# A hybrid block with RWKV and SSD mixers and gated feed-forward

A Trainium2 kernel in Tile, and a series of changes to it. Each change is traced through the code, then its result is given.

The kernel normalises 256 tokens, projects them with `gemm_a` and `gemm_b`, runs eight RWKV pairs and four SSD groups, adds their outputs into `h`, and ends with a gated feed-forward part and a last norm. Weights and activations of the large products are split into a rounded part and a remainder, so each such product is three matmuls that accumulate in one PSUM bank. The large products use four banks of pool `mm`; transposes, chunk matrices and recurrences use four banks of pool `mx`. The `Side` queue places the recurrence steps between the groups of projection matmuls, so that ScalarE and VectorE work on them while TensorE continues. Dependencies and slot releases follow the tile accesses; instructions passed through `keep_in_program_order` have a fixed order beyond that.

## The inputs

The reference program's inputs, by name, type and shape:

~~~text
x: float32 [1, 256, 2048]
norm1_g: float32 [1, 2048]
w_in: float32 [1, 2048, 11744]
ssd_conv_w: float32 [1, 4, 3072]
ssd_conv_b: float32 [1, 3072]
ssd_dt_bias: float32 [1, 32]
ssd_A_log: float32 [1, 32]
ssd_D: float32 [1, 32]
ssd_norm_g: float32 [1, 2048]
rwkv_mu: float32 [1, 6592]
rwkv_w0: float32 [1, 2048]
rwkv_w2: float32 [1, 96, 2048]
rwkv_a0: float32 [1, 2048]
rwkv_a2: float32 [1, 96, 2048]
rwkv_g2: float32 [1, 256, 2048]
rwkv_k_k: float32 [1, 2048]
rwkv_k_a: float32 [1, 2048]
rwkv_r_k: float32 [1, 2048]
rwkv_gn_w: float32 [1, 2048]
rwkv_gn_b: float32 [1, 2048]
w_out: float32 [1, 4096, 2048]
norm2_g: float32 [1, 2048]
w_gate: float32 [1, 2048, 5632]
w_up: float32 [1, 2048, 5632]
w_down: float32 [1, 5632, 2048]
norm_f_g: float32 [2048]
~~~

## The kernel

This version passes the check below. Parts that the changes do not touch are left out, as marked.

~~~python
import heapq
from collections import deque
from contextlib import ExitStack
import concourse.bass as bass
import concourse.tile as tile
from concourse import mybir
from concourse.masks import make_identity
from concourse._compat import with_exitstack
F32 = mybir.dt.float32
F32R = mybir.dt.float32r
AF = mybir.ActivationFunctionType
ALU = mybir.AluOpType
AX = mybir.AxisListType
P = 128
T = 256
D = 2048
KT = D // P
D_FF = 5632
CXBC = 2048
CDT = 5120
CR = 5152
CK = 7200
CV = 9248
CWD = 11296
CAD = 11392
CGD = 11488
DECAY = 0.6065306597126334
PREP = (1.081, 1.2, 4.2, 5.2, 5.536, 6.756, 8.05, 9.2)
AMATS = (0.132, 1.4, 2.027, 2.231, 2.69, 3.323, 6.493)
INV = (5.002, 6.276, 7.732, 9.62, 9.939, 11.691, 11.849, 12.652, 15.9)
STEPS = (0.667, 2.0, 5.0)
SSD = (0.9, 2.7, 4.842, 6.642, 8.442, 8.924, 10.724, 12.524, 12.657, 16.124)
CHAIN = (0.05, 1.043, 2.306, 3.569, 4.833, 5.933, 7.196, 8.459, 9.08, 11.159, 12.747, 13.38)
class Side:
    def __init__(self):
        self.q = []
        self.clock = 0
        self.n = 0
    def at(self, tick, fn):
        heapq.heappush(self.q, (self.clock + tick, self.n, fn))
        self.n += 1
    def spread(self, fns, t0, t1):
        for i, f in enumerate(fns):
            self.at(t0 + (t1 - t0) * (i + 0.5) / len(fns), f)
    def tick(self):
        self.clock += 1
        while self.q and self.q[0][0] <= self.clock:
            heapq.heappop(self.q)[2]()
    def drain(self):
        while self.q:
            heapq.heappop(self.q)[2]()
@with_exitstack
def tile_hybrid_block(ctx: ExitStack, tc: tile.TileContext, x, norm1_g, w_in, conv_w, conv_b, dt_bias, A_log, D_skip,
# ... lines 54 to 56 left out
    PS = bass.MemoryType.PSUM
# ... lines 58 to 61 left out
    const = ctx.enter_context(tc.tile_pool(name="const", bufs=1))
    big = ctx.enter_context(tc.tile_pool(name="big", bufs=1))
    wpool = ctx.enter_context(tc.tile_pool(name="wpool", bufs=3))
    mm = ctx.enter_context(tc.tile_pool(name="mm", bufs=4, space=PS))
    mx = ctx.enter_context(tc.tile_pool(name="mx", bufs=4, space=PS))
    dram = ctx.enter_context(tc.tile_pool(name="dram", bufs=2, space=bass.MemoryType.DRAM))
    side = Side()
    def mmt(name):
        return mm.tile([P, 2, T], F32, name=name, tag="mm")
    def mxt(name):
        return mx.tile([P, 512], F32, name=name, tag="mx")
    def bc(ap, n):
        return ap.unsqueeze(ap.ndim).broadcast_to(list(ap.shape) + [n])
    h = big.tile([P, 2, D], F32, name="h")
    xv = x.rearrange("(b p) d -> p b d", p=P)
    ident = const.tile([P, P], F32, name="ident")
    make_identity(nc, ident)
    def constcol(val, name):
        t = const.tile([P, 1], F32, name=name)
        nc.vector.memset(t, val)
        return t
    ones = const.tile([P, P], F32, name="ones")
# ... lines 84 to 91 left out
    warm = const.tile([P, 1], F32, name="warm")
    nc.scalar.activation(warm, eps6, AF.Sqrt)
    init_st = ExitStack()
    init = init_st.enter_context(tc.tile_pool(name="init", bufs=1))
    rown = init.tile([16, P], F32, name="rown")
    nc.sync.dma_start(out=rown, in_=norm1_g[0].rearrange("(r c) -> r c", c=P))
    rows = [init.tile([P, P], F32, name=f"rows{i}") for i in range(3)]
    def load_rows(i, r0, vec, n):
        nc.gpsimd.dma_start(out=rows[i][r0:r0 + n], in_=vec.rearrange("(r c) -> r c", c=P))
    nc.vector.memset(rows[1], 0.0)
# ... lines 102 to 115 left out
    trimask = const.tile([P, P], F32, name="trimask")
# ... lines 117 to 119 left out
    mask2 = const.tile([P, 2, 64], F32, name="mask2")
# ... lines 121 to 126 left out
    sel = const.tile([P, 2, P], F32, name="sel")
# ... lines 128 to 133 left out
    bmask = const.tile([P, 4], F32, name="bmask")
    nc.vector.tensor_reduce(bmask, ident[:, 0:64].rearrange("p (b t) -> p b t", t=16), axis=AX.X, op=ALU.add)
    bm2 = const.tile([P, 4], F32, name="bm2")
    nc.vector.tensor_reduce(bm2, ident[:, 64:128].rearrange("p (b t) -> p b t", t=16), axis=AX.X, op=ALU.add)
    nc.vector.tensor_tensor(bmask, bmask, bm2, ALU.add)
    pmask = const.tile([P, 2], F32, name="pmask")
    nc.vector.tensor_tensor(pmask, bmask[:, 0:2], bmask[:, 2:4], ALU.add)
    hmask = const.tile([P, 2], F32, name="hmask")
    nc.vector.tensor_tensor(hmask, bmask[:, 0:4:2], bmask[:, 1:4:2], ALU.add)
    msk16 = const.tile([P, 32], F32, name="msk16")
    nc.vector.memset(msk16, 0.0)
    nc.vector.tensor_copy(msk16[:, 0:16], pmask[:, 1:2].broadcast_to([P, 16]))
    smask = const.tile([P, 8, 64], mybir.dt.bfloat16, name="smask")
    nc.vector.memset(smask, 1.0)
    nc.vector.memset(smask[:, :, 0:1], 0.0)
    colN = const.tile([P, 16], F32, name="colN")
    ps = mxt("ps_cols")
    nc.tensor.transpose(out=ps[:, :16], in_=rown, identity=ident[:16, :16])
    tc.keep_in_program_order(nc.vector.tensor_copy(colN, ps[:, :16]))
    colA = const.tile([P, P], F32, name="colA")
    colB = const.tile([P, P], F32, name="colB")
    colC = const.tile([P, 96], F32, name="colC")
    def split(raw, order=lambda ins: ins):
        hi = wpool.tile(list(raw.shape), F32R, name="whi", tag="whi", bufs=4)
        lo = wpool.tile(list(raw.shape), F32R, name="wlo", tag="wlo", bufs=4)
        order(nc.scalar.copy(hi, raw))
        order(nc.vector.tensor_tensor(lo, raw, hi.bitcast(F32), ALU.subtract))
        return hi, lo
    uh = ul = R = None
    ssq = [const.tile([P, 2, 4], F32, name=f"ssq{i}") for i in range(3)]
    rstd = [const.tile([P, 2], F32, name=f"rstd{i}") for i in range(3)]
    def square(i, pool, b, n, eng, order=lambda ins: ins):
        src = h[:, b, n * 512:(n + 1) * 512]
        acc = ssq[i][:, b, n:n + 1]
        if eng == "act":
            order(nc.scalar.activation(pool.tile([P, 512], F32, name="sq_a"), src, AF.Square, accum_out=acc))
        else:
            order(nc.vector.scalar_tensor_tensor(pool.tile([P, 512], F32, name="sq_v"), src, 1.0, src, ALU.mult,
                                                 ALU.mult, accum_out=acc))
    def finish(i, b):
        r = rstd[i][:, b:b + 1]
        nc.vector.tensor_reduce(r, ssq[i][:, b], axis=AX.X, op=ALU.add)
        nc.scalar.activation(r, r, AF.Sqrt, bias=eps6, scale=1.0 / D)
        nc.vector.reciprocal(r, r)
        return r
    def row_scale(i, pool):
        nonlocal R
        ps = mxt("ps_R")
        for b in range(2):
            r = finish(i, b)
            dg = pool.tile([P, P], F32, name="diag_r")
            nc.vector.tensor_scalar(dg, ident, r, None, ALU.mult)
            nc.tensor.matmul(ps[:, b * P:(b + 1) * P], ones, dg, start=True, stop=True)
        R = const.tile([P, T], F32, name="R")
        nc.scalar.copy(R, ps[:, :T])
    def scaled(ps):
        nc.vector.tensor_tensor(ps, ps, R.unsqueeze(1).broadcast_to([P, 2, T]), ALU.mult)
        return ps
    def to_channels(n, gcol, order=lambda ins: ins):
        nonlocal uh, ul
        if n == 0:
            uh = big.tile([P, KT, T], F32R, name="uh")
            ul = big.tile([P, KT, T], F32R, name="ul")
        tiles = []
        for k2 in range(2):
            ps = mxt("ps_n").rearrange("p (a t) -> p a t", a=2)
            tiles.append(ps)
            for b in range(2):
                for j in range(2):
                    c = n * 512 + (2 * k2 + j) * P
                    order(nc.tensor.transpose(out=ps[:, j, b * P:(b + 1) * P], in_=h[:, b, c:c + P], identity=ident))
        def half(k2):
            ks = [(4 * n + 2 * k2 + j, tiles[k2][:, j]) for j in range(2)]
            for k, ps in ks:
                order(nc.scalar.activation(uh[:, k], ps, AF.Copy, scale=gcol[:, k:k + 1]))
            for k, ps in ks:
                order(nc.vector.scalar_tensor_tensor(ul[:, k], ps, gcol[:, k:k + 1], uh[:, k].bitcast(F32), ALU.mult,
                                                     ALU.subtract))
        return half
    def load_a(w, cols, k0):
        raw = wpool.tile([P, 4, 256], F32, name="raw", tag="raw", bufs=4)
        wv = w.rearrange("(k p) c -> p k c", p=P)
        for at, n, c in cols:
            nc.sync.dma_start(out=raw[:, :, at:at + n], in_=wv[:, k0:k0 + 4, c:c + n])
        return raw
    def gemm_a(w, cols, name, units=None):
        ps = mmt(name)
        for k0 in range(0, KT, 4):
            hi, lo = split(load_a(w, cols, k0)) if units is None else units(k0 // 4)
            for k in range(4):
                kt = k0 + k
                first, last = kt == 0, kt == KT - 1
                for b in range(2):
                    o = ps[:, b]
                    wh, wl = hi[:, k, b * P:(b + 1) * P], lo[:, k, b * P:(b + 1) * P]
                    nc.tensor.matmul(o, wh, uh[:, kt], start=first and b == 0, stop=False)
                    nc.tensor.matmul(o, wh, ul[:, kt], start=False, stop=False)
                    nc.tensor.matmul(o, wl, uh[:, kt], start=False, stop=last and b == 1)
            side.tick()
        return ps
    def gemm_b(w, r0, c0, acts, name):
        ps = [mmt(name).rearrange("p a t -> p (a t)") for _ in range(2)]
        n = len(acts)
        wv = w[r0:r0 + n * P, c0:c0 + 512].rearrange("(k p) c -> p k c", p=P)
        for k0 in range(0, n, 2):
            raw = wpool.tile([P, 2, 512], F32, name="raw", tag="raw", bufs=4)
            nc.sync.dma_start(out=raw, in_=wv[:, k0:k0 + 2])
            hi, lo = split(raw)
            for k in range(2):
                kt = k0 + k
                first, last = kt == 0, kt == n - 1
                ah, al = acts[kt]
                for b in range(2):
                    s = slice(b * P, (b + 1) * P)
                    nc.tensor.matmul(ps[b], ah[:, s], hi[:, k], start=first, stop=False)
                    nc.tensor.matmul(ps[b], ah[:, s], lo[:, k], start=False, stop=False)
                    nc.tensor.matmul(ps[b], al[:, s], hi[:, k], start=False, stop=last)
            side.tick()
        return ps
    def add_out(w, r0, ys, then=None):
        acts = [(yh[:, k], yl[:, k]) for yh, yl in ys for k in range(2)]
        for n in range(4):
            ps = gemm_b(w, r0, n * 512, acts, "ps_o")
            for b in range(2):
                d = h[:, b, n * 512:(n + 1) * 512]
                nc.vector.tensor_tensor(d, ps[b], d, ALU.add)
                if then is not None:
                    then(b, n)
# ... lines 262 to 268 left out
    def first(n):
        halves[n](0)
        hi_lo = split(raws[n], pin)
        halves[n](1)
        if n < 3:
            halves.append(to_channels(n + 1, colN, pin))
        for b in range(2):
            square(0, init, b, n, ("act", "vec")[b], pin)
        return hi_lo
# ... lines 278 to 284 left out
    omA = const.tile([P, 48], F32, name="omA")
    nc.vector.tensor_scalar(omA, colA[:, MU:MU + 48], -1.0, 1.0, ALU.mult, ALU.add)
    omB = const.tile([P, 4], F32, name="omB")
    nc.vector.tensor_scalar(omB, colB[:, GD:GD + 4], -1.0, 1.0, ALU.mult, ALU.add)
    hwa = const.tile([P, 48], F32, name="hwa")
    nc.vector.tensor_scalar(hwa[:, 0:32], colA[:, W0:W0 + 32], 0.5, None, ALU.mult)
    nc.vector.tensor_scalar(hwa[:, 32:48], colA[:, KA:KA + 16], 0.5, None, ALU.mult)
    oka = const.tile([P, 16], F32, name="oka")
    nc.vector.tensor_scalar(oka, hwa[:, 32:48], -1.0, 1.0, ALU.mult, ALU.add)
    def shift(dst, ps, om, m):
        nc.scalar.activation(dst, ps, AF.Copy, scale=om)
        nc.vector.scalar_tensor_tensor(dst[:, 1:], ps[:, :T - 1], m, dst[:, 1:], ALU.mult, ALU.add)
    lora = ctx.enter_context(tc.tile_pool(name="lora", bufs=1))
    wd_t = lora.tile([96, T], F32, name="wd_t")
    ad_t = lora.tile([96, T], F32, name="ad_t")
    gd_t = lora.tile([P, 2, T], F32, name="gd_t")
    ssdc = ctx.enter_context(tc.tile_pool(name="ssdc", bufs=1))
    ypool = ctx.enter_context(tc.tile_pool(name="ypool", bufs=2))
    est = ExitStack()
    rp = est.enter_context(tc.tile_pool(name="rp", bufs=1))
    pst = ExitStack()
    pp = pst.enter_context(tc.tile_pool(name="pp", bufs=1, side="right"))
# ... lines 307 to 314 left out
    dt_c = pp.tile([P, T], F32, name="dt_c", tag="tmp2", bufs=1)
    nc.vector.tensor_copy(dt_c, ps[:, 0])
    shift(ad_t, ps[:96, 1], omB[:96, 3:4], colB[:96, AD:AD + 1])
    dtb = ssdc.tile([P, 3, 32], F32, name="dtb")
    for j, v in enumerate((dt_bias, A_log, D_skip)):
        nc.gpsimd.dma_start(out=dtb[:, j], in_=v[0].partition_broadcast(P))
    dt = ssdc.tile([P, 2, 32], F32, name="dt")
    cs = ssdc.tile([P, 2, 32], F32, name="cs")
    cs_d = dram.tile([32, T], F32, name="cs_d", bufs=1)
    def dt_steps():
        nA = ssdc.tile([P, 32], F32, name="nA")
        v = [ssdc.tile([P, 2, 32], F32, name=f"dtv{i}") for i in range(4)]
# ... lines 327 to 340 left out
        def s2():
            nc.vector.tensor_scalar(v[3], v[2], 1.0 / 17, 1.0 / 15, ALU.mult, ALU.add)
            for c in (13, 11, 9, 7, 5, 3, 1):
                nc.vector.tensor_tensor(v[3], v[3], v[2], ALU.mult)
                nc.vector.tensor_scalar(v[3], v[3], 1.0 / c, None, ALU.add)
            nc.vector.scalar_tensor_tensor(v[3], v[3], 2.0, v[1], ALU.mult, ALU.mult)
            nc.vector.scalar_tensor_tensor(dt, v[0], 0.0, v[3], ALU.max, ALU.add)
            nc.vector.tensor_tensor(v[0], dt, nA.unsqueeze(1).broadcast_to(mid), ALU.mult)
            nc.vector.tensor_scalar(v[0], v[0], -1.0, None, ALU.mult)
        def s3():
# ... lines 351 to 356 left out
            cst = pp.tile([32, T], F32, name="cst", tag="tmp", bufs=1)
# ... lines 358 to 360 left out
    for t, f in zip(STEPS, dt_steps()):
        side.at(t, f)
    yq = deque()
    NCH = 8
    def rwkv_pair(pi, st):
        cb0 = 2 * pi
        def tl(name, shape=(P, 2, T), bufs=1, tag=None):
            return rp.tile(list(shape), F32, name=name, tag=tag or name, bufs=bufs)
        def pl(name, shape=(P, 2, T), bufs=1):
            return pp.tile(list(shape), F32, name=name, tag=name, bufs=bufs)
        def col(c, base, j):
            return c[:, base + cb0 + j:base + cb0 + j + 1]
        def ch(t):
            return t.rearrange("p b (c t) -> p (b c) t", c=4)
        def load():
            c0 = cb0 * P
            st["w2"] = pl("w2s", (96, 256))
            st["a2"] = pl("a2s", (96, 256))
            nc.sync.dma_start(out=st["w2"], in_=w2[:, c0:c0 + 256])
            nc.sync.dma_start(out=st["a2"], in_=a2[:, c0:c0 + 256])
        def load2():
            c0 = cb0 * P
            st["g2"] = tl("g2s", (P, 2, 256))
            nc.sync.dma_start(out=st["g2"], in_=g2[:, c0:c0 + 256].rearrange("(k p) c -> p k c", p=P))
            st["gnw"] = tl("gnw", (P, 2, 64))
            st["gnb"] = tl("gnb", (P, 2, 64))
            for t, src in ((st["gnw"], gn_w), (st["gnb"], gn_b)):
                s = src[0, c0:c0 + 256].rearrange("(b h v) -> h b v", h=2, v=64)
                for hh in range(2):
                    nc.sync.dma_start(out=t[hh * 64:(hh + 1) * 64], in_=s[hh].partition_broadcast(64))
        def decay():
            ps = mxt("ps_lw").rearrange("p (b t) -> p b t", b=2)
            th = pl("th")
            for j in range(2):
                nc.tensor.matmul(ps[:, j], st["w2"][:, j * P:(j + 1) * P], wd_t, start=True, stop=True)
            for j in range(2):
                nc.scalar.activation(th[:, j], ps[:, j], AF.Tanh, bias=col(hwa, 0, j), scale=0.5)
            nc.scalar.activation(th, th, AF.Identity, bias=half, scale=0.5)
            cst = th
            nc.vector.tensor_tensor_scan(cst.rearrange("p b t -> p (b t)"), smask.rearrange("p a b -> p (a b)"),
                                         th.rearrange("p b t -> p (b t)"), 0.0, ALU.mult, ALU.add)
            pr = pl("pr", (P, NCH, 65))
            nc.gpsimd.memset(pr[:, :, 0:1], 1.0)
            nc.scalar.activation(pr[:, :, 1:65], ch(cst), AF.Exp, scale=-DECAY)
            pin = pl("pin")
            nc.scalar.activation(pin, cst, AF.Exp, scale=DECAY)
            pt = tl("pt", (P, NCH), 3)
            nc.vector.tensor_copy(pt, pr[:, :, 64])
            st["pr"], st["pin"], st["pt"] = pr, pin, pt
        def rate():
            ps = mxt("ps_la").rearrange("p (b t) -> p b t", b=2)
            ta = pl("ta")
            for j in range(2):
                nc.tensor.matmul(ps[:, j], st["a2"][:, j * P:(j + 1) * P], ad_t, start=True, stop=True)
            for j in range(2):
                nc.scalar.activation(ta[:, j], ps[:, j], AF.Tanh, bias=col(hwa, 16, j), scale=0.5)
            st["ta"] = ta
# ... lines 418 to 426 left out
        def keys2():
            q, kp, ta, pin = (st[n] for n in ("q", "kp", "ta", "pin"))
            nc.vector.scalar_tensor_tensor(ta, ta, 1.0, q, ALU.add, ALU.mult)
            bt = tl("bt")
            nc.vector.tensor_tensor(bt, ta, pin, ALU.mult)
            kt = tl("kt")
            nc.vector.tensor_tensor(kt, kp, pin, ALU.mult)
            st["bt"], st["kt"] = bt, kt
        def keysum():
            red = tl("red", (P, 2, NCH, 2), 2)
            sq = pl("tmp")
            nc.scalar.activation(sq, st["q"], AF.Square)
            headsum(red[:, 0], sq)
            st["red"] = red
        def headsum(dst, src):
            tr = pl("tmp2", (P, NCH, 64))
            nc.vector.transpose(tr.rearrange("p c t -> p (c t)"), src.rearrange("p b t -> p (b t)"))
            nc.vector.tensor_reduce(dst.rearrange("p c s -> p (c s)"),
                                    tr.rearrange("p c (s t) -> p (c s) t", t=32), axis=AX.X, op=ALU.add)
        def recept():
            ar = tl("ar", (P, NCH, 2, 64), 2)
            nc.vector.tensor_tensor(ar[:, :, 0], ch(st["q"]), st["pr"][:, :, 0:64], ALU.mult)
            nc.vector.tensor_tensor(ar[:, :, 1], ch(st["r"]), st["pr"][:, :, 1:65], ALU.mult)
            st["ar"] = ar
        def sums():
# ... lines 452 to 465 left out
            st["nn"], st["bon"] = nn, bon
        def hd(t, hh):
            return t[hh * 64:(hh + 1) * 64]
        def swap(dst, src, tmp):
            fl = src.rearrange("p a t -> p (a t)")
            nc.vector.transpose(tmp.rearrange("p a t -> p (a t)"), fl)
            nc.vector.transpose(dst.rearrange("p a t -> p (a t)"), fl)
            dv = dst.rearrange("p a (s t) -> p a s t", s=2)
            tv = tmp.rearrange("p a (s t) -> p a s t", s=2)
            for hh in range(2):
                for a in range(2):
                    p0, p1 = hh * 64 + 32 * a, hh * 64 + 32 * (1 - a)
                    nc.scalar.copy(dv[p0:p0 + 32, :, 1 - a], tv[p1:p1 + 32, :, a])
        def tok(name, key):
            def f():
                src = st[key]
                st[name] = tl(name, (P, NCH, 64), 2)
                swap(st[name], ch(src), pl("tmp2", (P, NCH, 64)))
            return f
        def amat(name, key, half):
            def f():
                if half == 0:
                    st[name] = tl(name, (P, NCH, 2, 64), 2)
                dst = st[name]
                src = ch(st[key])
                ps = mxt("ps_a").rearrange("p (c t) -> p c t", c=4)
                for c in range(4):
                    for hh in range(2):
                        nc.tensor.matmul(hd(ps, hh)[:, c], hd(src, hh)[:, half * 4 + c],
                                         hd(st["ar"], hh)[:, half * 4 + c].rearrange("p a t -> p (a t)"),
                                         start=True, stop=True)
                nc.vector.tensor_tensor(dst[:, half * 4:half * 4 + 4].rearrange("p c a t -> p c (a t)"), ps,
                                        mask2.rearrange("p a t -> p (a t)").unsqueeze(1).broadcast_to([P, 4, P]),
                                        ALU.mult)
                if name == "atb":
                    d = dst[:, half * 4:half * 4 + 4, 0]
                    nc.vector.tensor_tensor(d, d, bc(st["nn"][:, half * 4:half * 4 + 4], 64), ALU.mult)
            return f
        def inv_out():
            tm = tl("t1", (P, NCH, 4, 16), 2)
            nc.vector.tensor_tensor(tm, st["atb"][:, :, 0].rearrange("p c (b t) -> p c b t", t=16),
                                    bc(bmask, 16).unsqueeze(1).broadcast_to([P, NCH, 4, 16]), ALU.mult)
            dg = tl("dg", (P, NCH, 16))
            nc.vector.tensor_reduce(dg, tm.rearrange("p c b t -> p c t b"), axis=AX.X, op=ALU.add)
            sc = dram.tile([NCH, P, 16], F32, name="sc_n")
            nc.sync.dma_start(out=sc.rearrange("c p t -> p c t"), in_=dg)
            nb = tl("nb", (64, 272))
            nc.sync.dma_start(out=nb[:, :256].rearrange("p (i t) -> p i t", t=16),
                              in_=sc.rearrange("c (x i) t -> (c x) i t", i=16))
            xb = tl("xb", (64, 272))
            nc.gpsimd.memset(xb, 0.0)
            nc.gpsimd.memset(xb[:, 0:256:17], 1.0)
            st["nb"], st["xb"] = nb, xb
        def inv_level(s):
            def f():
                nb, xb = st["nb"], st["xb"]
                nm = 8 // s
                def blocks(t, at, swap):
                    v = t[:, :nm * 34 * s].rearrange("p (m x) -> p m x", m=nm)[:, :, at:at + 16 * s]
                    v = v.rearrange("p m (j t) -> p m j t", t=16)[:, :, :, 0:s]
                    return v.rearrange("p m j t -> p m t j") if swap else v
                n21 = blocks(nb, s, False)
                x11 = blocks(xb, 0, True)
                if s == 1:
                    nc.vector.tensor_copy(blocks(xb, 16, False), n21)
                    return
                x22 = blocks(xb, 17 * s, False)
                x21 = blocks(xb, 16 * s, False)
                tt = tl("tt", (64, 64), 2)
                if s == 2:
                    cut = [(slice(0, nm), r) for r in range(s)]
                    shp = [64, nm, s, s]
                    tv = tt[:, :nm * s * s].rearrange("p (r m c) -> p m r c", r=s, c=s)
                else:
                    cut = [(m, slice(0, s)) for m in range(nm)]
                    shp = [64, s, s, s]
                    tv = tt[:, :nm * s * s].rearrange("p (m r c) -> p m r c", r=s, c=s)
                tj = tv.rearrange("p m j c -> p m c j")
                def product(out, a, b):
                    for m, r in cut:
                        pd = tl("pd", (64, 512), 2, tag="t1")
                        pv = pd[:, :shp[1] * s * s].rearrange("p (a c j) -> p a c j", c=s, j=s)
                        bb = b[:, m] if s == 2 else b[:, m].unsqueeze(1)
                        nc.vector.tensor_tensor(pv, a[:, m, r].unsqueeze(2).broadcast_to(shp), bb.broadcast_to(shp),
                                                ALU.mult)
                        nc.vector.tensor_reduce(out[:, m, r], pv, axis=AX.X, op=ALU.add)
                product(tv, n21.rearrange("p m j r -> p m r j"), x11)
                product(x21, x22, tj)
            return f
        def inv_in():
            sc = dram.tile([NCH, P, 16], F32, name="sc_X")
            nc.sync.dma_start(out=sc.rearrange("c (x i) t -> (c x) i t", i=16),
                              in_=st["xb"][:, :256].rearrange("p (t c) -> p t c", c=16))
            cm = tl("cm", (P, NCH, 16), 2)
            nc.sync.dma_start(out=cm, in_=sc.rearrange("c p t -> p c t"))
            st["X"], st["XT"] = tl("X", (P, NCH, 32)), tl("XT", (P, NCH, 32))
            shp = [P, NCH, 2, 16]
            nc.vector.tensor_tensor(st["X"].rearrange("p c (b t) -> p c b t", t=16), cm.unsqueeze(2).broadcast_to(shp),
                                    bc(pmask, 16).unsqueeze(1).broadcast_to(shp), ALU.mult)
            turn("XT", "X")
        def turn(dst, src):
            nc.vector.transpose(st[dst].rearrange("p c t -> p (c t)"), st[src].rearrange("p c t -> p (c t)"))
        def blocks32(out, lhs, rhs, rows):
            for c in range(NCH):
                for r, o in rows:
                    nc.tensor.matmul(out[o:o + 32, c], lhs[r:r + 32, c], rhs[r:r + 32, c], start=True, stop=True)
        D4 = [(q, q) for q in (0, 32, 64, 96)]
        def psb():
            return mxt("ps_b")[:, :NCH * 32].rearrange("p (c t) -> p c t", t=32)
        def lev16a():
            ps = psb()
            at = st["atb"][:, :, 0].rearrange("p c (m t) -> p c m t", m=2)
            for m in range(2):
                blocks32(ps, at[:, :, m], st["X"], [(h0 + 32 * m, h0 + 32 * m) for h0 in (0, 64)])
            t1 = tl("t1s", (P, NCH, 32))
            nc.vector.tensor_tensor(t1, ps, msk16.unsqueeze(1).broadcast_to([P, NCH, 32]), ALU.mult)
            st["t1"] = t1
        def lev16b():
            ps = psb()
            blocks32(ps, st["t1"], st["XT"], D4)
            nc.vector.tensor_tensor(st["XT"], ps, st["XT"], ALU.add)
            turn("X", "XT")
        def lev32a():
            ps = psb()
            blocks32(ps, st["atb"][:, :, 0, 32:64], st["X"], [(0, 32), (64, 96)])
            t1 = tl("t1s", (P, NCH, 32))
            for h0 in (32, 96):
                nc.scalar.copy(t1[h0:h0 + 32], ps[h0:h0 + 32])
            st["t1"] = t1
            xf = tl("XF", (P, NCH, 2, 32), 2)
            shp = [P, NCH, 2, 32]
            nc.vector.tensor_tensor(xf, st["XT"].unsqueeze(2).broadcast_to(shp),
                                    bc(hmask, 32).unsqueeze(1).broadcast_to(shp), ALU.mult)
            st["XF"] = xf
        def lev32b():
            ps = psb()
            blocks32(ps, st["t1"], st["XT"], [(32, 0), (96, 64)])
            for h0 in (0, 64):
                nc.scalar.copy(st["XF"][h0:h0 + 32, :, 1], ps[h0:h0 + 32])
            st["XF"] = st["XF"].rearrange("p c s t -> p c (s t)")
        def step_r(c):
            def f():
                ps = mxt("ps_r").rearrange("p (b t) -> p b t", b=8)
                for j in range(2):
                    cc = 4 * j + c
                    for hh in range(2):
                        nc.tensor.matmul(hd(ps, hh)[:, j], hd(st["atk"], hh)[:, cc, 0], hd(st["vt"], hh)[:, cc],
                                         start=True, stop=c == 0)
                    if c:
                        for hh in range(2):
                            nc.tensor.matmul(hd(ps, hh)[:, j], hd(st["ar"], hh)[:, cc, 0], hd(st["S"], hh)[:, j],
                                             start=False, stop=True)
                rs = tl("rs", (P, 2, 64), 2)
                nc.scalar.copy(rs, ps[:, 0:2])
                ps = mxt("ps_w").rearrange("p (b t) -> p b t", b=8)
                for j in range(2):
                    for hh in range(2):
                        nc.tensor.matmul(hd(ps, hh)[:, j], hd(st["XF"], hh)[:, 4 * j + c], hd(rs, hh)[:, j],
                                         start=True, stop=True)
                ws = tl("ws", (P, 2, 64), 2)
                nc.vector.tensor_tensor(ws, ps[:, 0:2], bc(st["nn"][:, c::4], 64), ALU.mult)
                st["ws"] = ws
            return f
        def step_s(c):
            def f():
                ws = st["ws"]
                if c < 3:
                    ps = mxt("ps_s").rearrange("p (b t) -> p b t", b=8)
                    for j in range(2):
                        cc = 4 * j + c
                        for hh in range(2):
                            nc.tensor.matmul(hd(ps, hh)[:, j], hd(st["ktt"], hh)[:, cc], hd(st["vt"], hh)[:, cc],
                                             start=True, stop=False)
                        for hh in range(2):
                            nc.tensor.matmul(hd(ps, hh)[:, j], hd(st["btt"], hh)[:, cc], hd(ws, hh)[:, j],
                                             start=False, stop=True)
                    sn = tl("sn", (P, 2, 64), 2)
                    pt = st["pt"][:, c::4]
                    if c:
                        nc.vector.tensor_tensor(sn, ps[:, 0:2], st["S"], ALU.add)
                        nc.vector.tensor_tensor(sn, sn, bc(pt, 64), ALU.mult)
                    else:
                        nc.vector.tensor_tensor(sn, ps[:, 0:2], bc(pt, 64), ALU.mult)
                ps = mxt("ps_y").rearrange("p (b t) -> p b t", b=8)
                for j in range(2):
                    cc = 4 * j + c
                    for hh in range(2):
                        nc.tensor.matmul(hd(ps, hh)[:, j], hd(st["atk"], hh)[:, cc, 1], hd(st["vt"], hh)[:, cc],
                                         start=True, stop=False)
                    for hh in range(2):
                        nc.tensor.matmul(hd(ps, hh)[:, j], hd(st["atb"], hh)[:, cc, 1], hd(ws, hh)[:, j],
                                         start=False, stop=c == 0)
                    if c:
                        for hh in range(2):
                            nc.tensor.matmul(hd(ps, hh)[:, j], hd(st["ar"], hh)[:, cc, 1], hd(st["S"], hh)[:, j],
                                             start=False, stop=True)
                if c == 0:
                    st["Y"] = tl("Y", (P, NCH, 64))
                nc.scalar.copy(st["Y"][:, c::4], ps[:, 0:2])
                if c < 3:
                    st["S"] = sn
            return f
        def gnorm():
            Y = st["Y"]
# ... lines 670 to 681 left out
        def gnorm2():
            Y = st["Y"]
# ... lines 684 to 690 left out
        def final():
# ... lines 692 to 700 left out
            yh = ypool.tile([P, 2, T], F32R, name="yh")
            yl = ypool.tile([P, 2, T], F32R, name="yl")
# ... lines 703 to 730 left out
    def out_rwkv(pi):
        if pi >= 0:
            add_out(w_out, 2048 + pi * 256, [yq.popleft()])
    for pi in range(8):
# ... lines 735 to 737 left out
        for i, (n, c) in enumerate((("k", CK), ("v", CV), ("r", CR))):
            ps = scaled(gemm_a(w_in, [(0, 256, c + pi * 256)], "ps_rkv"))
            t = pp.tile([P, 2, T], F32, name="rkv", tag="t" + n, bufs=1)
# ... lines 741 to 747 left out
    xzst = ExitStack()
    def conv(dst, ps, blk):
        w = [colC[:, 24 * j + blk:24 * j + blk + 1] for j in range(4)]
        nc.scalar.activation(dst, ps, AF.Identity, bias=colB[:, CB + blk:CB + blk + 1], scale=w[3])
        for s in range(1, 4):
            nc.vector.scalar_tensor_tensor(dst[:, s:], ps[:, :T - s], w[3 - s], dst[:, s:], ALU.mult, ALU.add)
    for i in range(4):
        ps = scaled(gemm_a(w_in, [(0, 256, CXBC + 2048 + i * 256)], "ps_bc"))
        if i == 0:
            pst.close()
            bcp = xzst.enter_context(tc.tile_pool(name="bcp", bufs=1, side="right"))
            xz = xzst.enter_context(tc.tile_pool(name="xz", bufs=2, side="right"))
            BC = bcp.tile([P, 2, 4, T], F32, name="BC")
# ... lines 761 to 767 left out
    def ssd_group(g, xc, zs):
        st = {}
        def tl(name, shape, bufs=1, tag=None):
            return sp.tile(list(shape), F32, name=name, tag=tag or name, bufs=bufs)
# ... lines 772 to 795 left out
        def lmat(c):
            def f():
                L = tl("L", (P, 8, P), 2)
                for e in range(8):
                    nc.vector.tensor_scalar(L[:, e], st["csb"][:, e, c * P:(c + 1) * P],
                                            cs[:, c, 8 * g + e:8 * g + e + 1], 0.0, ALU.subtract, ALU.min)
                nc.scalar.activation(L, L, AF.Exp)
                st["L"] = L
                xd = tl("xd", (P, 8, 64), 2)
                nc.vector.tensor_tensor(xd, st["xt"][:, c], bc(dt[:, c, hs], 64), ALU.mult)
                st["xd"] = xd
            return f
        def diag(c):
            def f():
                L = st["L"]
                nc.vector.tensor_tensor(L, L, st["cb"][:, c].unsqueeze(1).broadcast_to([P, 8, P]), ALU.mult)
                ps = mxt("ps_yd").rearrange("p (e v) -> p e v", e=8)
                for e in range(8):
                    nc.tensor.matmul(ps[:, e], L[:, e], st["xd"][:, e], start=True, stop=True)
                y = tl("y", (P, 8, 64), 2)
                nc.vector.tensor_tensor(y, st["xt"][:, c], bc(dtb[:, 2, hs], 64), ALU.mult)
                nc.vector.tensor_tensor(y, ps, y, ALU.add)
                st["y"] = y
            return f
# ... lines 820 to 830 left out
        def off():
            ec = tl("ec", (P, 8))
            nc.scalar.activation(ec, cs[:, 1, hs], AF.Exp)
            ps = mxt("ps_of").rearrange("p (e v) -> p e v", e=8)
            nc.tensor.matmul(ps, BC[:, 1, g, P:T], st["sv"], start=True, stop=True)
            t = tl("xs", (P, 8, 64))
            nc.vector.tensor_tensor(t, ps, bc(ec, 64), ALU.mult)
            nc.vector.tensor_tensor(st["y"], st["y"], t, ALU.add)
        def post(c):
            def f():
                y = st["y"].rearrange("p e v -> p (e v)")
                nc.vector.tensor_tensor(y, y, zs[:, c], ALU.mult)
                sq = tl("xs", (P, 8, 64))
                ss = tl("ss", (P, 1), 2)
                nc.scalar.activation(sq.rearrange("p e v -> p (e v)"), y, AF.Square, accum_out=ss)
                nc.scalar.activation(ss, ss, AF.Sqrt, bias=eps5, scale=1.0 / 512)
                nc.vector.reciprocal(ss, ss)
                nc.vector.tensor_scalar(y, y, ss, None, ALU.mult)
                ps = mxt("ps_yc").rearrange("p (a t) -> p a t", a=4)
                for j in range(4):
                    nc.tensor.transpose(out=ps[:, j], in_=y[:, j * P:(j + 1) * P], identity=ident)
                if c == 0:
                    st["yq"] = [tuple(ypool.tile([P, 2, T], F32R, name=n) for n in ("yh", "yl")) for _ in range(2)]
                    yq.extend(st["yq"])
                for j in range(4):
                    yh, yl = (t[:, j % 2, c * P:(c + 1) * P] for t in st["yq"][j // 2])
                    gg = colB[:, NS + 4 * g + j:NS + 4 * g + j + 1]
                    nc.scalar.activation(yh, ps[:, j], AF.Copy, scale=gg)
                    nc.vector.scalar_tensor_tensor(yl, ps[:, j], gg, yh.bitcast(F32), ALU.mult, ALU.subtract)
# ... lines 860 to 862 left out
    for g in range(4):
        xc = []
        for i in range(2):
            ps = scaled(gemm_a(w_in, [(0, 256, CXBC + g * 512 + i * 256)], "ps_xs"))
            t = xz.tile([P, 2, T], F32, name="xc", tag=f"xc{i}")
# ... lines 868 to 873 left out
        else:
            add_out(w_out, (g - 2) * 512, [yq.popleft() for _ in range(2)])
        psz = gemm_b(w_in, 0, g * 512, uacts, "ps_z")
        zs = xz.tile([P, 2, 512], F32, name="zs")
        for b in range(2):
            nc.scalar.activation(zs[:, b], psz[b], AF.Silu, scale=rstd[0][:, b:b + 1])
        side.drain()
        if g == 0:
            est.close()
            est = ExitStack()
            sp = est.enter_context(tc.tile_pool(name="sp", bufs=1))
        for t, f in zip(SSD, ssd_group(g, xc, zs)):
            side.at(t if g < 3 else t / 3, f)
    add_out(w_out, 2 * 512, [yq.popleft() for _ in range(2)])
    side.drain()
    npool = tc.alloc_tile_pool(name="npool", bufs=2, side="right")
    def after(b, n):
        square(1, npool, b, n, ("act", "vec")[b])
        if b == 1:
            half = to_channels(n, colB[:, N2:N2 + KT])
            half(0)
            half(1)
    add_out(w_out, 3 * 512, [yq.popleft() for _ in range(2)], after)
    est.close()
    r1 = [finish(1, b) for b in range(2)]
    npool.release()
    xzst.close()
    fp = ctx.enter_context(tc.tile_pool(name="fp", bufs=2))
    gfb = fp.tile([P, D], F32, name="gfb", bufs=1)
    nc.gpsimd.dma_start(out=gfb, in_=norm_f_g.partition_broadcast(P))
    uacts = [(uh[:, k], ul[:, k]) for k in range(KT)]
    def back(gt, ah, al):
        def f():
            for b in range(2):
                ps = mxt("ps_t").rearrange("p (k t) -> p k t", k=4)
                for k in range(4):
                    nc.tensor.transpose(out=ps[:, k], in_=gt[:, b, k * P:(k + 1) * P], identity=ident)
                s = slice(b * P, (b + 1) * P)
                nc.scalar.copy(ah[:, :, s], ps)
                nc.vector.tensor_tensor(al[:, :, s], ps, ah[:, :, s].bitcast(F32), ALU.subtract)
        return f
    prev = None
    for j in range(D_FF // 512):
        c = j * 512
        ah = fp.tile([P, 4, T], F32R, name="ah")
        al = fp.tile([P, 4, T], F32R, name="al")
        sg = fp.tile([P, 2, 512], F32, name="sg", bufs=1)
        gt = fp.tile([P, 2, 512], F32, name="gt", bufs=1)
        for b, ps in enumerate(gemm_b(w_gate, 0, c, uacts, "ps_gt")):
            nc.scalar.activation(sg[:, b], ps, AF.Silu, scale=r1[b])
        for b, ps in enumerate(gemm_b(w_up, 0, c, uacts, "ps_up")):
            nc.vector.scalar_tensor_tensor(gt[:, b], ps, r1[b], sg[:, b], ALU.mult, ALU.mult)
        side.at(1.5, back(gt, ah, al))
        if prev is not None:
            add_out(w_down, prev[0], prev[1])
        prev = (c, [(ah[:, :2], al[:, :2]), (ah[:, 2:], al[:, 2:])])
    side.drain()
    add_out(w_down, prev[0], prev[1][:1])
    (yh, yl), r0 = prev[1][1], prev[0] + 256
    ws = []
    for n in range(4):
        raw = wpool.tile([P, 2, 512], F32, name="raw", tag="raw", bufs=4)
        nc.sync.dma_start(out=raw, in_=w_down[r0:r0 + 256, n * 512:(n + 1) * 512].rearrange("(k p) c -> p k c", p=P))
        hi = fp.tile([P, 2, 512], F32R, name="dhi", bufs=4)
        lo = fp.tile([P, 2, 512], F32R, name="dlo", bufs=4)
        nc.scalar.copy(hi, raw)
        nc.vector.tensor_tensor(lo, raw, hi.bitcast(F32), ALU.subtract)
        ws.append((hi, lo))
    ov = out.rearrange("(b p) d -> p b d", p=P)
    hg = [[fp.tile([P, 512], F32, name="hg", bufs=8) for _ in range(4)] for _ in range(2)]
    for b in range(2):
        s = slice(b * P, (b + 1) * P)
        for n, (hi, lo) in enumerate(ws):
            ps = mmt("ps_f").rearrange("p a t -> p (a t)")
            for k in range(2):
                nc.tensor.matmul(ps, yh[:, k, s], hi[:, k], start=k == 0, stop=False)
                nc.tensor.matmul(ps, yh[:, k, s], lo[:, k], start=False, stop=False)
                nc.tensor.matmul(ps, yl[:, k, s], hi[:, k], start=False, stop=k == 1)
            c = slice(n * 512, (n + 1) * 512)
            nc.vector.tensor_tensor(h[:, b, c], ps, h[:, b, c], ALU.add)
            square(2, fp, b, n, "act")
# ... lines 955 to 968 left out
_INS = ["x", "norm1_g", "w_in", "ssd_conv_w", "ssd_conv_b", "ssd_dt_bias", "ssd_A_log", "ssd_D", "ssd_norm_g", "rwkv_mu",
        "rwkv_w0", "rwkv_w2", "rwkv_a0", "rwkv_a2", "rwkv_g2", "rwkv_k_k", "rwkv_k_a", "rwkv_r_k", "rwkv_gn_w",
        "rwkv_gn_b", "w_out", "norm2_g", "w_gate", "w_up", "w_down", "norm_f_g"]
_OUTS = [((1, 256, 2048), "float32")]
def kernel(**inputs):
# ... lines 974 to 980 left out
    for name in _INS:
        a = _np.ascontiguousarray(inputs[name])
        arrays[f"in_{name}_dram"] = a
        args.append(nc.dram_tensor(f"in_{name}_dram", a.shape, _mybir.dt.from_np(a.dtype), kind="ExternalInput").ap())
    for i, (shape, dtype) in enumerate(_OUTS):
        dt = _mybir.dt.from_np(_np.dtype(dtype))
        args.append(nc.dram_tensor(f"out_{i}_dram", shape, dt, kind="ExternalOutput").ap())
# ... lines 988 to 992 left out
~~~

## The check

Each version is built for the chip and then run in the instruction-level simulator with its race detector on. The run must end, and the outputs must be finite and agree with the reference within bounds. A version can fail by a data race (a PSUM bank conflict among them), a semaphore race, a deadlock, NaN or inf, wrong values, a read of memory that it has not written, or a refusal by the build. The simulator fills memory that was never written with NaN and refuses most reads of bytes that still belong to an earlier tile. Tile gives a tile its slot at its first write; tiles of one tag take their slots in the order in which the code first writes them, while other ready work may be reordered; a deadlock over slots is found when the kernel is built.

## Change 1, to the kernel above

~~~diff
--- before.py
+++ after.py
@@ -381,13 +381,16 @@
         def load2():
             c0 = cb0 * P
             st["g2"] = tl("g2s", (P, 2, 256))
-            nc.sync.dma_start(out=st["g2"], in_=g2[:, c0:c0 + 256].rearrange("(k p) c -> p k c", p=P))
+            for at, n, c in ((0, P, 0), (P, 64, 192), (192, 64, P)):
+                nc.sync.dma_start(out=st["g2"][:, :, at:at + n],
+                                  in_=g2[:, c0 + c:c0 + c + n].rearrange("(k p) c -> p k c", p=P))
             st["gnw"] = tl("gnw", (P, 2, 64))
             st["gnb"] = tl("gnb", (P, 2, 64))
             for t, src in ((st["gnw"], gn_w), (st["gnb"], gn_b)):
                 s = src[0, c0:c0 + 256].rearrange("(b h v) -> h b v", h=2, v=64)
                 for hh in range(2):
-                    nc.sync.dma_start(out=t[hh * 64:(hh + 1) * 64], in_=s[hh].partition_broadcast(64))
+                    for b in range(2):
+                        nc.sync.dma_start(out=hd(t, 1 - hh if b else hh)[:, b], in_=s[hh, b].partition_broadcast(64))
         def decay():
             ps = mxt("ps_lw").rearrange("p (b t) -> p b t", b=2)
             th = pl("th")
@@ -553,23 +556,26 @@
                 product(x21, x22, tj)
             return f
         def inv_in():
-            sc = dram.tile([NCH, P, 16], F32, name="sc_X")
-            nc.sync.dma_start(out=sc.rearrange("c (x i) t -> (c x) i t", i=16),
-                              in_=st["xb"][:, :256].rearrange("p (t c) -> p t c", c=16))
-            cm = tl("cm", (P, NCH, 16), 2)
-            nc.sync.dma_start(out=cm, in_=sc.rearrange("c p t -> p c t"))
-            st["X"], st["XT"] = tl("X", (P, NCH, 32)), tl("XT", (P, NCH, 32))
-            shp = [P, NCH, 2, 16]
-            nc.vector.tensor_tensor(st["X"].rearrange("p c (b t) -> p c b t", t=16), cm.unsqueeze(2).broadcast_to(shp),
-                                    bc(pmask, 16).unsqueeze(1).broadcast_to(shp), ALU.mult)
-            turn("XT", "X")
-        def turn(dst, src):
-            nc.vector.transpose(st[dst].rearrange("p c t -> p (c t)"), st[src].rearrange("p c t -> p (c t)"))
+            xbt = tl("xbt", (64, 16, 16), 2, tag="t1")
+            xv = st["xb"][:, :256].rearrange("p (t c) -> p t c", c=16)
+            nc.vector.tensor_copy(xbt, xv.rearrange("p t c -> p c t"))
+            for key, src in (("XT", xbt), ("X", xv)):
+                sc = dram.tile([NCH, P, 16], F32, name="sc_" + key)
+                nc.sync.dma_start(out=sc.rearrange("c (x i) t -> (c x) i t", i=16), in_=src)
+                cm = tl("cm", (P, NCH, 16), 2)
+                nc.sync.dma_start(out=cm, in_=sc.rearrange("c p t -> p c t"))
+                dst = tl(key, (P, NCH, 32))
+                shp = [P, NCH, 2, 16]
+                nc.vector.tensor_tensor(dst.rearrange("p c (b t) -> p c b t", t=16),
+                                        cm.unsqueeze(2).broadcast_to(shp),
+                                        bc(pmask, 16).unsqueeze(1).broadcast_to(shp), ALU.mult)
+                st[key] = dst
         def blocks32(out, lhs, rhs, rows):
             for c in range(NCH):
                 for r, o in rows:
                     nc.tensor.matmul(out[o:o + 32, c], lhs[r:r + 32, c], rhs[r:r + 32, c], start=True, stop=True)
         D4 = [(q, q) for q in (0, 32, 64, 96)]
+        D2 = [(0, 0), (64, 64)]
         def psb():
             return mxt("ps_b")[:, :NCH * 32].rearrange("p (c t) -> p c t", t=32)
         def lev16a():
@@ -581,10 +587,14 @@
             nc.vector.tensor_tensor(t1, ps, msk16.unsqueeze(1).broadcast_to([P, NCH, 32]), ALU.mult)
             st["t1"] = t1
         def lev16b():
-            ps = psb()
-            blocks32(ps, st["t1"], st["XT"], D4)
-            nc.vector.tensor_tensor(st["XT"], ps, st["XT"], ALU.add)
-            turn("X", "XT")
+            psx = psb()
+            pst_ = psb()
+            blocks32(pst_, st["t1"], st["XT"], D4)
+            blocks32(psx, st["XT"], st["t1"], D2)
+            for h0 in (0, 64):
+                xx = st["X"][h0:h0 + 32]
+                nc.vector.tensor_tensor(xx, psx[h0:h0 + 32], xx, ALU.add)
+            nc.vector.tensor_tensor(st["XT"], pst_, st["XT"], ALU.add)
         def lev32a():
             ps = psb()
             blocks32(ps, st["atb"][:, :, 0, 32:64], st["X"], [(0, 32), (64, 96)])
@@ -895,39 +905,30 @@
             half(1)
     add_out(w_out, 3 * 512, [yq.popleft() for _ in range(2)], after)
     est.close()
-    r1 = [finish(1, b) for b in range(2)]
+    row_scale(1, npool)
     npool.release()
     xzst.close()
     fp = ctx.enter_context(tc.tile_pool(name="fp", bufs=2))
     gfb = fp.tile([P, D], F32, name="gfb", bufs=1)
     nc.gpsimd.dma_start(out=gfb, in_=norm_f_g.partition_broadcast(P))
-    uacts = [(uh[:, k], ul[:, k]) for k in range(KT)]
-    def back(gt, ah, al):
-        def f():
-            for b in range(2):
-                ps = mxt("ps_t").rearrange("p (k t) -> p k t", k=4)
-                for k in range(4):
-                    nc.tensor.transpose(out=ps[:, k], in_=gt[:, b, k * P:(k + 1) * P], identity=ident)
-                s = slice(b * P, (b + 1) * P)
-                nc.scalar.copy(ah[:, :, s], ps)
-                nc.vector.tensor_tensor(al[:, :, s], ps, ah[:, :, s].bitcast(F32), ALU.subtract)
-        return f
     prev = None
     for j in range(D_FF // 512):
-        c = j * 512
-        ah = fp.tile([P, 4, T], F32R, name="ah")
-        al = fp.tile([P, 4, T], F32R, name="al")
-        sg = fp.tile([P, 2, 512], F32, name="sg", bufs=1)
-        gt = fp.tile([P, 2, 512], F32, name="gt", bufs=1)
-        for b, ps in enumerate(gemm_b(w_gate, 0, c, uacts, "ps_gt")):
-            nc.scalar.activation(sg[:, b], ps, AF.Silu, scale=r1[b])
-        for b, ps in enumerate(gemm_b(w_up, 0, c, uacts, "ps_up")):
-            nc.vector.scalar_tensor_tensor(gt[:, b], ps, r1[b], sg[:, b], ALU.mult, ALU.mult)
-        side.at(1.5, back(gt, ah, al))
+        acts = []
+        for i in range(2):
+            c = j * 512 + i * 256
+            ah = fp.tile([P, 2, T], F32R, name="ah", bufs=5)
+            al = fp.tile([P, 2, T], F32R, name="al", bufs=5)
+            acts.append((ah, al))
+            psg = scaled(gemm_a(w_gate, [(0, 256, c)], "ps_gt"))
+            sg = fp.tile([P, 2, T], F32, name="sg")
+            nc.scalar.activation(sg, psg, AF.Silu)
+            psu = scaled(gemm_a(w_up, [(0, 256, c)], "ps_up"))
+            nc.vector.tensor_tensor(sg, psu, sg, ALU.mult)
+            nc.scalar.copy(ah, sg)
+            nc.vector.tensor_tensor(al, sg, ah.bitcast(F32), ALU.subtract)
         if prev is not None:
-            add_out(w_down, prev[0], prev[1])
-        prev = (c, [(ah[:, :2], al[:, :2]), (ah[:, 2:], al[:, 2:])])
-    side.drain()
+            add_out(w_down, *prev)
+        prev = (j * 512, acts)
     add_out(w_down, prev[0], prev[1][:1])
     (yh, yl), r0 = prev[1][1], prev[0] + 256
     ws = []
~~~

The change reorders how `load2` places `g2`, `gnw` and `gnb`, forms `X` and `XT` without `turn`, and rebuilds the feed-forward loop on `gemm_a` and `scaled`. Two things are to be checked: whether the head order `load2` gives block 1 matches the data its readers combine with it, and whether `lev16b` updates every row of `X` that `lev32a` reads.

`load2` fills columns 128 to 191 of `g2s` from offset 192 and columns 192 to 255 from offset 128. For `b` of 1 it puts `s[hh, b]` into `hd(t, 1 - hh if b else hh)`. In block 1, each head's gate columns and norm weights therefore stand in the other head's place.

The data keep the natural order. `step_r` and `step_s` multiply `hd(..., hh)` by `hd(..., hh)` into `hd(ps, hh)`, `swap` stays inside one `hh`, and `out_rwkv` takes rows of `w_out` from `2048 + pi * 256` upward. The readers of `g2`, `gnw` and `gnb` are lines that the diff does not touch, written for the natural placement. Two of four heads in each of eight pairs, 16 of 32, take another head's weights and gate. The values stay finite, and `add_out` spreads them over all 2048 columns of `h`.

`lev16b` updates `X` rows 0 to 31 and 64 to 95 through `D2`, and `lev32a` reads exactly those rows, so the second place holds. The output is wrong through the first.

Verdict: it gives wrong values.

Result: the version gave wrong values.

~~~text
output 0 (1, 256, 2048): relative error 8.270e-01 (under 2e-2 is asked for); farthest at (0, 147, 1342): -2.9529342651367188 for 8.912002563476562
~~~

## Change 2, to the kernel above

~~~diff
--- before.py
+++ after.py
@@ -570,6 +570,7 @@
                 for r, o in rows:
                     nc.tensor.matmul(out[o:o + 32, c], lhs[r:r + 32, c], rhs[r:r + 32, c], start=True, stop=True)
         D4 = [(q, q) for q in (0, 32, 64, 96)]
+        D2 = [(0, 0), (64, 64)]
         def psb():
             return mxt("ps_b")[:, :NCH * 32].rearrange("p (c t) -> p c t", t=32)
         def lev16a():
@@ -895,39 +896,30 @@
             half(1)
     add_out(w_out, 3 * 512, [yq.popleft() for _ in range(2)], after)
     est.close()
-    r1 = [finish(1, b) for b in range(2)]
+    row_scale(1, npool)
     npool.release()
     xzst.close()
     fp = ctx.enter_context(tc.tile_pool(name="fp", bufs=2))
     gfb = fp.tile([P, D], F32, name="gfb", bufs=1)
     nc.gpsimd.dma_start(out=gfb, in_=norm_f_g.partition_broadcast(P))
-    uacts = [(uh[:, k], ul[:, k]) for k in range(KT)]
-    def back(gt, ah, al):
-        def f():
-            for b in range(2):
-                ps = mxt("ps_t").rearrange("p (k t) -> p k t", k=4)
-                for k in range(4):
-                    nc.tensor.transpose(out=ps[:, k], in_=gt[:, b, k * P:(k + 1) * P], identity=ident)
-                s = slice(b * P, (b + 1) * P)
-                nc.scalar.copy(ah[:, :, s], ps)
-                nc.vector.tensor_tensor(al[:, :, s], ps, ah[:, :, s].bitcast(F32), ALU.subtract)
-        return f
     prev = None
     for j in range(D_FF // 512):
-        c = j * 512
-        ah = fp.tile([P, 4, T], F32R, name="ah")
-        al = fp.tile([P, 4, T], F32R, name="al")
-        sg = fp.tile([P, 2, 512], F32, name="sg", bufs=1)
-        gt = fp.tile([P, 2, 512], F32, name="gt", bufs=1)
-        for b, ps in enumerate(gemm_b(w_gate, 0, c, uacts, "ps_gt")):
-            nc.scalar.activation(sg[:, b], ps, AF.Silu, scale=r1[b])
-        for b, ps in enumerate(gemm_b(w_up, 0, c, uacts, "ps_up")):
-            nc.vector.scalar_tensor_tensor(gt[:, b], ps, r1[b], sg[:, b], ALU.mult, ALU.mult)
-        side.at(1.5, back(gt, ah, al))
+        acts = []
+        for i in range(2):
+            c = j * 512 + i * 256
+            ah = fp.tile([P, 2, T], F32R, name="ah", bufs=5)
+            al = fp.tile([P, 2, T], F32R, name="al", bufs=5)
+            acts.append((ah, al))
+            psg = scaled(gemm_a(w_gate, [(0, 256, c)], "ps_gt"))
+            sg = fp.tile([P, 2, T], F32, name="sg")
+            nc.scalar.activation(sg, psg, AF.Silu)
+            psu = scaled(gemm_a(w_up, [(0, 256, c)], "ps_up"))
+            nc.vector.tensor_tensor(sg, psu, sg, ALU.mult)
+            nc.scalar.copy(ah, sg)
+            nc.vector.tensor_tensor(al, sg, ah.bitcast(F32), ALU.subtract)
         if prev is not None:
-            add_out(w_down, prev[0], prev[1])
-        prev = (c, [(ah[:, :2], al[:, :2]), (ah[:, 2:], al[:, 2:])])
-    side.drain()
+            add_out(w_down, *prev)
+        prev = (j * 512, acts)
     add_out(w_down, prev[0], prev[1][:1])
     (yh, yl), r0 = prev[1][1], prev[0] + 256
     ws = []
~~~

The change computes the feed-forward gate and up products with `gemm_a`, scales them by `R` from `row_scale(1, npool)`, drops the transposes in `back`, and defines `D2`. Two things are to be checked: whether the second `R` can take its single `const` slot and holds the second norm's factors, and whether five slots of `ah` and `al` keep each pair intact until `add_out` has read it.

`const` has one slot for `R`. In the printed lines its earlier tile is read only by `scaled`, the last time on `ps_xs` with `g` of 3, and `row_scale(1, npool)` stands after that loop. The new tile's first write, `nc.scalar.copy(R, ps[:, :T])`, therefore waits only for readers that come earlier in the code. By then `after` has filled all four columns of `ssq[1]` for both `b`; `finish` turns them into 1/rms, and `ones` times the diagonal puts token t's factor in column t on every partition. `gemm_a` leaves channels on partitions and tokens in the free dimension, so `scaled` multiplies each token by its own factor.

Each trip of `j` writes two `ah` and two `al`. The pair of trip `j` is read by `add_out` after the writes of trip `j + 1`, so four tiles are live against five slots. A sixth write waits for matmuls already issued by an earlier `add_out`. Channels run as `j * 512 + i * 256 + k * 128`, the row order of `gemm_b`. `D2` is not read.

Verdict: it passes the check.

Result: the version passed the check.

## Change 3, to the kernel above

~~~diff
--- before.py
+++ after.py
@@ -553,23 +553,26 @@
                 product(x21, x22, tj)
             return f
         def inv_in():
-            sc = dram.tile([NCH, P, 16], F32, name="sc_X")
-            nc.sync.dma_start(out=sc.rearrange("c (x i) t -> (c x) i t", i=16),
-                              in_=st["xb"][:, :256].rearrange("p (t c) -> p t c", c=16))
-            cm = tl("cm", (P, NCH, 16), 2)
-            nc.sync.dma_start(out=cm, in_=sc.rearrange("c p t -> p c t"))
-            st["X"], st["XT"] = tl("X", (P, NCH, 32)), tl("XT", (P, NCH, 32))
-            shp = [P, NCH, 2, 16]
-            nc.vector.tensor_tensor(st["X"].rearrange("p c (b t) -> p c b t", t=16), cm.unsqueeze(2).broadcast_to(shp),
-                                    bc(pmask, 16).unsqueeze(1).broadcast_to(shp), ALU.mult)
-            turn("XT", "X")
-        def turn(dst, src):
-            nc.vector.transpose(st[dst].rearrange("p c t -> p (c t)"), st[src].rearrange("p c t -> p (c t)"))
+            xbt = tl("xbt", (64, 16, 16), 2, tag="t1")
+            xv = st["xb"][:, :256].rearrange("p (t c) -> p t c", c=16)
+            nc.vector.tensor_copy(xbt, xv.rearrange("p t c -> p c t"))
+            for key, src in (("XT", xbt), ("X", xv)):
+                sc = dram.tile([NCH, P, 16], F32, name="sc_" + key)
+                nc.sync.dma_start(out=sc.rearrange("c (x i) t -> (c x) i t", i=16), in_=src)
+                cm = tl("cm", (P, NCH, 16), 2)
+                nc.sync.dma_start(out=cm, in_=sc.rearrange("c p t -> p c t"))
+                dst = tl(key, (P, NCH, 32))
+                shp = [P, NCH, 2, 16]
+                nc.vector.tensor_tensor(dst.rearrange("p c (b t) -> p c b t", t=16),
+                                        cm.unsqueeze(2).broadcast_to(shp),
+                                        bc(pmask, 16).unsqueeze(1).broadcast_to(shp), ALU.mult)
+                st[key] = dst
         def blocks32(out, lhs, rhs, rows):
             for c in range(NCH):
                 for r, o in rows:
                     nc.tensor.matmul(out[o:o + 32, c], lhs[r:r + 32, c], rhs[r:r + 32, c], start=True, stop=True)
         D4 = [(q, q) for q in (0, 32, 64, 96)]
+        D2 = [(0, 0), (64, 64)]
         def psb():
             return mxt("ps_b")[:, :NCH * 32].rearrange("p (c t) -> p c t", t=32)
         def lev16a():
@@ -581,10 +584,14 @@
             nc.vector.tensor_tensor(t1, ps, msk16.unsqueeze(1).broadcast_to([P, NCH, 32]), ALU.mult)
             st["t1"] = t1
         def lev16b():
-            ps = psb()
-            blocks32(ps, st["t1"], st["XT"], D4)
-            nc.vector.tensor_tensor(st["XT"], ps, st["XT"], ALU.add)
-            turn("X", "XT")
+            psx = psb()
+            pst_ = psb()
+            blocks32(pst_, st["t1"], st["XT"], D4)
+            blocks32(psx, st["XT"], st["t1"], D2)
+            for h0 in (0, 64):
+                xx = st["X"][h0:h0 + 32]
+                nc.vector.tensor_tensor(xx, psx[h0:h0 + 32], xx, ALU.add)
+            nc.vector.tensor_tensor(st["XT"], pst_, st["XT"], ALU.add)
         def lev32a():
             ps = psb()
             blocks32(ps, st["atb"][:, :, 0, 32:64], st["X"], [(0, 32), (64, 96)])
~~~

The change has `inv_in` load `X` and `XT` separately through DRAM from `xb` and a transposed copy `xbt`, and has `lev16b` update two row groups of `X` by matmul instead of `turn`. Two things are to be checked: whether every row of `X` read after `lev16b` is among those it updates, and whether `xbt` can share tag `t1` without losing live data or blocking.

`t1` is nonzero only in rows 16 to 31 and columns 0 to 15 of each 32-row group, through `msk16`. `psx` is the transpose of `XT` times `t1`, and `pst_` is the transpose of `t1` times `XT`, so the two are transposes of each other. Both matmul sets read `XT` before the `tensor_tensor` that changes it. `D2` updates `X` rows 0 to 31 and 64 to 95. After that `X` is read only by `lev32a`, through source rows 0 and 64 of `[(0, 32), (64, 96)]`. `psx` is written and read on the same 64 partitions, so every row that is read is updated.

Tag `t1` has two slots, shared by `tm`, `pd`, `ysw` in `final` and now `xbt`. `tm` and each `pd` are consumed by the `tensor_reduce` that follows, and `ysw` by the copies in `swap`, so no live value is left when `xbt` is written. `xbt` holds 256 elements per partition against 512 for `tm`. Its only reader is the `sc_XT` store a few lines on in `inv_in`, so its slot waits for nothing later in the code. `sc_XT` and `sc_X` have their own tags.

Verdict: it passes the check.

Result: the version passed the check.

## Change 4, on top of change 2

~~~diff
--- before.py
+++ after.py
@@ -159,7 +159,7 @@
         order(nc.scalar.copy(hi, raw))
         order(nc.vector.tensor_tensor(lo, raw, hi.bitcast(F32), ALU.subtract))
         return hi, lo
-    uh = ul = R = None
+    ua = uh = ul = R = None
     ssq = [const.tile([P, 2, 4], F32, name=f"ssq{i}") for i in range(3)]
     rstd = [const.tile([P, 2], F32, name=f"rstd{i}") for i in range(3)]
     def square(i, pool, b, n, eng, order=lambda ins: ins):
@@ -553,18 +553,20 @@
                 product(x21, x22, tj)
             return f
         def inv_in():
-            sc = dram.tile([NCH, P, 16], F32, name="sc_X")
-            nc.sync.dma_start(out=sc.rearrange("c (x i) t -> (c x) i t", i=16),
-                              in_=st["xb"][:, :256].rearrange("p (t c) -> p t c", c=16))
-            cm = tl("cm", (P, NCH, 16), 2)
-            nc.sync.dma_start(out=cm, in_=sc.rearrange("c p t -> p c t"))
-            st["X"], st["XT"] = tl("X", (P, NCH, 32)), tl("XT", (P, NCH, 32))
-            shp = [P, NCH, 2, 16]
-            nc.vector.tensor_tensor(st["X"].rearrange("p c (b t) -> p c b t", t=16), cm.unsqueeze(2).broadcast_to(shp),
-                                    bc(pmask, 16).unsqueeze(1).broadcast_to(shp), ALU.mult)
-            turn("XT", "X")
-        def turn(dst, src):
-            nc.vector.transpose(st[dst].rearrange("p c t -> p (c t)"), st[src].rearrange("p c t -> p (c t)"))
+            xbt = tl("xbt", (64, 16, 16), 2, tag="t1")
+            xv = st["xb"][:, :256].rearrange("p (t c) -> p t c", c=16)
+            nc.vector.tensor_copy(xbt, xv.rearrange("p t c -> p c t"))
+            for key, src in (("XT", xbt), ("X", xv)):
+                sc = dram.tile([NCH, P, 16], F32, name="sc_" + key)
+                nc.sync.dma_start(out=sc.rearrange("c (x i) t -> (c x) i t", i=16), in_=src)
+                cm = tl("cm", (P, NCH, 16), 2)
+                nc.sync.dma_start(out=cm, in_=sc.rearrange("c p t -> p c t"))
+                dst = tl(key, (P, NCH, 32))
+                shp = [P, NCH, 2, 16]
+                nc.vector.tensor_tensor(dst.rearrange("p c (b t) -> p c b t", t=16),
+                                        cm.unsqueeze(2).broadcast_to(shp),
+                                        bc(pmask, 16).unsqueeze(1).broadcast_to(shp), ALU.mult)
+                st[key] = dst
         def blocks32(out, lhs, rhs, rows):
             for c in range(NCH):
                 for r, o in rows:
@@ -582,10 +584,14 @@
             nc.vector.tensor_tensor(t1, ps, msk16.unsqueeze(1).broadcast_to([P, NCH, 32]), ALU.mult)
             st["t1"] = t1
         def lev16b():
-            ps = psb()
-            blocks32(ps, st["t1"], st["XT"], D4)
-            nc.vector.tensor_tensor(st["XT"], ps, st["XT"], ALU.add)
-            turn("X", "XT")
+            psx = psb()
+            pst_ = psb()
+            blocks32(pst_, st["t1"], st["XT"], D4)
+            blocks32(psx, st["XT"], st["t1"], D2)
+            for h0 in (0, 64):
+                xx = st["X"][h0:h0 + 32]
+                nc.vector.tensor_tensor(xx, psx[h0:h0 + 32], xx, ALU.add)
+            nc.vector.tensor_tensor(st["XT"], pst_, st["XT"], ALU.add)
         def lev32a():
             ps = psb()
             blocks32(ps, st["atb"][:, :, 0, 32:64], st["X"], [(0, 32), (64, 96)])
~~~

The change replaces `turn` with a separate DRAM round trip for `XT` in `inv_in` and a second matmul set over `D2` in `lev16b`, and initialises a name `ua`. Two things are to be checked: whether `xbt` and `xv` deliver `XT` and `X` as exact transposes block by block, and whether the rows of `X` outside `D2` have no reader after `lev16b`.

`xb` has one partition per chunk and block of 16 rows, 64 in all. `xv` views it as rows `t` by columns `c`, and `xbt` copies `xv.rearrange("p t c -> p c t")`, the transpose of each 16 by 16 block. Each source goes through its own `sc` tile into its own `cm`, and the load reads the `sc` tile that the DMA before it wrote, a tracked dependency. `pmask` puts even blocks in columns 0 to 15, odd ones in 16 to 31, and zeros elsewhere. Transposing a 32 by 32 block with two diagonal blocks transposes each in place, so `XT` equals what `turn` gave. `cm` has two slots and two writes per call.

`D2` leaves rows 32 to 63 and 96 to 127 of `X` without the update. `lev32a` reads `X` rows 0 to 31 and 64 to 95, and builds `XF` from `XT`. `lev32b` reads `t1` and `XT`, and `pst_` updates `XT` over all four groups of `D4`. The other rows of `X` have no reader after `lev16b`, and `ua` is never read.

Verdict: it passes the check.

Result: the version passed the check.

## Change 5, on top of change 4

~~~diff
--- before.py
+++ after.py
@@ -159,7 +159,7 @@
         order(nc.scalar.copy(hi, raw))
         order(nc.vector.tensor_tensor(lo, raw, hi.bitcast(F32), ALU.subtract))
         return hi, lo
-    ua = uh = ul = R = None
+    uh = ul = R = None
     ssq = [const.tile([P, 2, 4], F32, name=f"ssq{i}") for i in range(3)]
     rstd = [const.tile([P, 2], F32, name=f"rstd{i}") for i in range(3)]
     def square(i, pool, b, n, eng, order=lambda ins: ins):
@@ -902,7 +902,7 @@
             half(1)
     add_out(w_out, 3 * 512, [yq.popleft() for _ in range(2)], after)
     est.close()
-    row_scale(1, npool)
+    r1 = [finish(1, b) for b in range(2)]
     npool.release()
     xzst.close()
     fp = ctx.enter_context(tc.tile_pool(name="fp", bufs=2))
~~~

The change replaces `row_scale(1, npool)` with two `finish(1, b)` calls collected in `r1`, and removes the name `ua`. Two things are to be checked: whether the `R` that `scaled` applies to `psg` and `psu` holds the second norm's factors, and whether no remaining line depends on `ua`.

`scaled` multiplies by the enclosing name `R`, and `row_scale` is the printed function that assigns it, under `nonlocal R`. `R` has to be a tile when `ps_rkv` is scaled, long before `after` fills `ssq[1]`, so that tile cannot hold the second norm's factors. The two `finish(1, b)` calls write `rstd[1]` and return its columns in `r1`, and nothing in the loop over `j` reads either: `psg` and `psu` go through `scaled`.

`h` has meanwhile received the mixers' outputs through `add_out`, and `after` rebuilds `uh` and `ul` from the new `h` with the gains in `colB` alone. The token factor is left to `scaled`, which applies 1/rms of the earlier `h`. `AF.Silu` is not linear and the product takes the wrong factor on both sides, so every `ah` and `al` is off, and `add_out` puts the error into `h`. The old tile was never released, so no released or unwritten bytes are read and all values are finite.

`ua` stood only in its initialiser, and no line reads it. The output is wrong through `R`.

Verdict: it gives wrong values.

Result: the version gave wrong values.

~~~text
output 0 (1, 256, 2048): relative error 2.999e-01 (under 2e-2 is asked for); farthest at (0, 158, 1814): -4.320742607116699 for -0.060404691845178604
~~~
